# A change to a kernel

A Trainium2 kernel in Tile. Each change is traced through the code before it is run; then its result is given, and at the end why.

## The inputs

From the reference program:

~~~python
D_MODEL = 1024
BATCH = 1
SEQ = 256
DEPTH = 1
CHUNK = 64
MIX_WIDTH = D_MODEL
CONV_WIDTH = MIX_WIDTH // 2
CONV_KSIZE = 31
RW_WIDTH = MIX_WIDTH - CONV_WIDTH
RW_HEAD_DIM = 64
RW_HEADS = RW_WIDTH // RW_HEAD_DIM
LORA_W = 64
LORA_A = 64
LORA_G = 128
RW_PROJ = 3 * RW_WIDTH + LORA_W + LORA_A + LORA_G
IN_PROJ = 2 * CONV_WIDTH + RW_PROJ
PEER_HEADS = 8
PEER_NKEYS = 128
PEER_TOPK = 16
PEER_QDIM = 256
PEER_N_EXPERTS = PEER_NKEYS * PEER_NKEYS
PEER_TOKEN_BLOCK = 128
ALPHA = (2.0 * DEPTH) ** 0.25
BETA = (8.0 * DEPTH) ** -0.25
LN_EPS = 1e-5
GN_EPS = 64e-5
MEM_LEN = 256
HEAD_DIM = 64
EPS = 1e-6
CONV_CH = D_MODEL // 4
MOBA_WIDTH = D_MODEL // 2
N_MOBA_HEADS = MOBA_WIDTH // HEAD_DIM
GLA_WIDTH = D_MODEL // 4
N_GLA_HEADS = 4
GLA_DV = GLA_WIDTH // N_GLA_HEADS
GLA_DK = GLA_DV // 2
GLA_KEY_WIDTH = N_GLA_HEADS * GLA_DK
GLA_GATE_RANK = 16
GLA_GATE_NORMALIZER = 16.0
GLA_CHUNK = 64
MOBA_BLOCK = 256
MOBA_TOPK = 3
MOBA_QCHUNK = 32
CONV_K = 3
N_XATTN_HEADS = 4
def setup_inputs(seed=0):
    out = dict(first_inputs(seed))
    for name, value in second_inputs(seed + 1).items():
        if name != "x":
            out[name + "_2"] = value
    return out
def setup_inputs(seed=0):
    import zlib
    import numpy as np
    out = dict(_drawn_inputs(seed))
    spreads = {}
    factors = {'cond_b': 3.762,
     'conv_b': 6.8,
     'conv_ln_g': 8.0,
     'conv_ln_b': 8.0,
     'rw_w2': 8.0,
     'rw_a0': 8.0,
     'rw_kk': 8.0,
     'rw_ka': 7.241,
     'rw_rk': 3.635,
     'rw_lnx_g': 8.0,
     'rw_lnx_b': 8.0,
     'sc_conv_b_2': 6.086,
     'gla_b_gate_2': 8.0,
     'gla_norm_g_2': 3.992,
     'norm_xattn_g_2': 8.0,
     'norm_mem_g_2': 7.272,
     'ffn_conv_b_2': 23.459,
     'norm_ffn_g_2': 8.0}
    for name, (base, spread) in spreads.items():
        noise = np.random.default_rng([zlib.crc32(name.encode()), seed]).standard_normal(out[name].shape)
        drawn = base * np.exp(spread * noise) if base else spread * noise
        out[name] = __import__('jax').numpy.asarray(drawn.astype(out[name].dtype))
    for name, factor in factors.items():
        out[name] = (out[name] * factor).astype(out[name].dtype)
    return out
~~~

## The kernel

This version passes the check below. Parts that the changes do not touch are left out, as marked.

~~~python
import math
from contextlib import ExitStack
import numpy as np
import concourse.bass as bass
import concourse.tile as tile
from concourse import mybir
from concourse._compat import with_exitstack
F32 = mybir.dt.float32
F32R = mybir.dt.float32r
BF16 = mybir.dt.bfloat16
F16 = mybir.dt.float16
U32 = mybir.dt.uint32
AF = mybir.ActivationFunctionType
OP = mybir.AluOpType
AX = mybir.AxisListType
P = 128
T = 256
D = 1024
KC = 8
ALPHA = 2.0 ** 0.25
LN_EPS = 1e-5
GN_EPS = 64e-5
EPS = 1e-6
RES_EPS = LN_EPS / ALPHA**2
NEXP = 128
NFF = 2752
NZA = 74
NTK = 18
W2_ORDER = (0, 4, 1, 5, 2, 6, 3, 7, 24, 19, 18, 8, 9, 10, 11, 20, 21, 22, 23, 14, 15, 16, 17, 12, 13)
WO2_ORDER = (6, 7, 2, 3, 4, 5, 0, 1)
COLS = [
    ("c", 8), ("cond_b", 48), ("mu_shift", 14), ("conv_w", 124), ("conv_b", 4), ("conv_ln_g", 4),
    ("conv_ln_b", 4), ("rw_a0", 4), ("rw_kk", 4), ("rw_ka", 4), ("rw_rk", 4), ("rw_lnx_g", 4),
    ("rw_lnx_b", 4), ("ln1_g", 8), ("ln1_b", 8), ("ln2_g", 8), ("ln2_b", 8),
    ("norm_mix_g_2", 8), ("norm_xattn_g_2", 8), ("norm_mem_g_2", 8), ("norm_ffn_g_2", 8),
# ... lines 36 to 43 left out
NCOL = _o
C64 = -math.exp(-0.5)
def _consts():
    i = np.arange(P)
    parts = {}
    parts["ident"] = np.eye(P)
    parts["ones"] = np.ones((P, P))
    parts["bones"] = (i[:, None] // 64 == i[None, :] // 64) * 1.0
    mid = (i[:, None] < 64) * 1.0
    inc = (i[:, None] <= i[None, :]) * 1.0
    tri = np.concatenate([-mid, inc - mid, mid], 1)
    parts["tri_w"] = tri * np.float32(C64)
    parts["tri_g"] = tri / 16.0
    parts["msk"] = np.concatenate([i[:, None] < i[None, :], i[:, None] <= i[None, :]], 1) * 1.0
    parts["hblk"] = (i[:, None] // 32 == np.arange(T)[None, :] // 64) * 1.0
    lv = []
    for n in (1, 2, 4, 8, 16, 32, 64):
        a, b = i[:, None], i[None, :]
        lv.append((a // (2 * n) == b // (2 * n)) & (b % (2 * n) >= n) & (a % (2 * n) < n))
    parts["lvl"] = np.concatenate(lv, 1) * 1.0
    parts["eps"] = np.broadcast_to(np.array([LN_EPS, GN_EPS, EPS, RES_EPS])[None, :], (P, 4))
    parts["iota"] = np.broadcast_to(i[None, :], (P, P)) * 1.0
    parts["iota16"] = np.broadcast_to(np.arange(16)[None, :], (P, 16)) * 1.0
    tt = np.concatenate([i, i + P])
    rel = np.arange(T)[None, :] - tt[:, None]
    rel = np.where(rel <= 0, rel, -1.0e9)
    parts["rel"] = np.concatenate([rel[:P, :P], rel[P:]], 1)
    group = {"ident": 0, "ones": 0, "bones": 0, "eps": 0, "tri_w": 1, "msk": 1, "lvl": 1, "iota": 2, "iota16": 2}
    off, arrs = {}, ([], [], [], [])
    for k, v in parts.items():
        w = group.get(k, 3)
        off[k] = (w, sum(a.shape[1] for a in arrs[w]), v.shape[1])
        arrs[w].append(v.astype(np.float32))
    return off, [np.ascontiguousarray(np.concatenate(a, 1)) for a in arrs]
CONST_OFF, CONST = _consts()
def _col(v):
    v = np.asarray(v).reshape(-1)
    return v.reshape(-1, P).T
def _blocks(w):
    k, n = w.shape
    return np.ascontiguousarray(w.reshape(k // P, P, n // P, P).transpose(2, 1, 0, 3).reshape(n // P, P, k))
def _host(i):
    i = {k: np.asarray(v) for k, v in i.items()}
    a = {}
    a["xT"] = np.ascontiguousarray(i["x"][0].T.reshape(KC, P, T).transpose(1, 0, 2))
    a["memT"] = np.ascontiguousarray(i["mem_2"][0].T.reshape(KC, P, T).transpose(1, 0, 2))
    a["c_row"] = np.ascontiguousarray(np.broadcast_to(i["c"], (P, D)))
    fcw, fcb = i["ffn_conv_w_2"][0], i["ffn_conv_b_2"][0]
    order = np.concatenate([np.arange(0, 21 * P), np.arange(NFF, NFF + 21 * P), np.arange(21 * P, NFF), np.arange(NFF + 21 * P, 2 * NFF)])
    src = {
        "conv_w": i["conv_w"].reshape(31, 4, P).transpose(1, 0, 2).reshape(-1),
        "sc_conv_w_2": i["sc_conv_w_2"][0].reshape(3, 2, P).transpose(1, 0, 2).reshape(-1),
        "gla_norm_g_2": np.concatenate([i["gla_norm_g_2"][0], i["gla_norm_g_2"][0]]),
        "ffn_conv_w_2": fcw[:, order].reshape(3, 43, P).transpose(1, 0, 2).reshape(-1),
        "ffn_conv_b_2": fcb[order],
    }
    a["cols"] = np.ascontiguousarray(np.concatenate([_col(src.get(n, i[n])) for n, _ in COLS], 1))
    a["consts0"], a["consts1"], a["consts2"], a["consts3"] = CONST
    pairs = [j for b in range(8) for j in (b, 8 + b)] + list(range(16, 48))
    a["cond"] = i["cond_w"].T.reshape(48, P, D)[pairs].transpose(1, 0, 2)
    w = i["w_in"]
    wr = w[:, 1024:]
    cv = [_blocks(w[:, n * P : (n + 1) * P]) for b in (2, 3, 0) for n in (4 + b, b)]
    head = np.concatenate([wr[:, 1536:], wr[:, 512:1024], w[:, 5 * P : 6 * P], w[:, P : 2 * P]], 1)
    a["w_in"] = np.concatenate([head.reshape(KC, P, D), _blocks(wr[:, :512]), _blocks(wr[:, 1024:1536])] + cv, 0)
    a["w2"] = np.concatenate([i["rw_w2"], i["rw_w0"][None, :]], 0)
    a["a2"] = np.ascontiguousarray(i["rw_a2"])
    a["g2"] = np.ascontiguousarray(i["rw_g2"])
# ... lines 112 to 126 left out
    wd = i["ffn_w_down_2"][0]
    a["w_down"] = np.concatenate([wd, wd[21 * P:]], 0).reshape(22, P, D)
    return {k: np.ascontiguousarray(v) for k, v in a.items()}
def r3(ap, b):
    return ap.rearrange("p (b t) -> p b t", b=b)
@with_exitstack
def body(ctx: ExitStack, tc: tile.TileContext, A: dict, out: bass.AP):
    nc = tc.nc
    pe, act, dve, pool, sp = nc.tensor, nc.scalar, nc.vector, nc.gpsimd, nc.sync
    cp = ctx.enter_context(tc.tile_pool(name="cp", bufs=1))
    wp = ctx.enter_context(tc.tile_pool(name="wp", bufs=1))
    pp = ctx.enter_context(tc.tile_pool(name="pp", bufs=8, space=bass.MemoryType.PSUM))
    def bank(name="bk"):
        return pp.tile([P, 512], F32, tag="bk", name=name)
    cols = cp.tile([P, NCOL], F32, name="cols")
    cst = [cp.tile(CONST[0].shape, F32, name="cst0"), None, cp.tile(CONST[2].shape, F32, name="cst2"), None]
    def col(name, j=0, n=1):
        o = COL0[name] + j
        return cols[:, o : o + n]
    def con(name):
        w, o, n = CONST_OFF[name]
        return cst[w][:, o : o + n]
    xres = cp.tile([P, KC, T], F32, name="xres")
# ... lines 150 to 153 left out
    ident, ones, bones = con("ident"), con("ones"), con("bones")
    mod = cp.tile([P, 48], F32, name="mod")
    omu = cp.tile([P, 14], F32, name="omu")
    def wraw(src):
        t = wp.tile([P, D], F32, tag="wraw", name="wraw", bufs=3)
        sp.dma_start(t, src)
        return t
    def wsplit(raw, sub=None):
        hi = wp.tile([P, D], F32R, tag="whi", name="whi", bufs=3)
        lo = wp.tile([P, D], F32R, tag="wlo", name="wlo", bufs=3)
        act.activation(hi, raw, AF.Copy)
        (sub or dve).tensor_tensor(lo, raw, hi, op=OP.subtract)
        return hi, lo
    def wload(src, sub=None):
        return wsplit(wraw(src), sub)
    def mm3(wh, wl, job):
        for k, (o, ahi, alo, first, last) in enumerate(job):
            w = wh[:, k * P : (k + 1) * P]
            pe.matmul(o, w, ahi, start=first, stop=False)
            pe.matmul(o, w, alo, start=False, stop=False)
        for k, (o, ahi, alo, first, last) in enumerate(job):
            pe.matmul(o, wl[:, k * P : (k + 1) * P], ahi, start=False, stop=last)
# ... lines 176 to 185 left out
    def ahead():
        key = next(seq)
        if key:
            n, j = key
            cur.append((key, wload(A[n][j], pool if j % 2 and (n == "wq" or n == "u" and j < 2 * NTK) else dve)))
    def take(key):
        got, w = cur.pop(0)
        assert got == key, (got, key)
        return w
    def project(n, j, o, ahi, alo):
        mm3(*take((n, j)), [(o, ahi[:, k], alo[:, k], k == 0, k == KC - 1) for k in range(KC)])
        ahead()
    def kjob(acc, ahi, alo, first, last):
        return [(accv(acc, b), ahi, alo, first and b % 2 == 0, last and b % 2 == 1) for b in range(KC)]
    def project_k(n, j, acc, ahi, alo, first, last):
        mm3(*take((n, j)), kjob(acc, ahi, alo, first, last))
        ahead()
    def accv(acc, b):
        return acc[b // 2][:, (b % 2) * T : (b % 2) * T + T]
    def rms_split(x3, gname, hi, lo, sq, b):
        g = col(gname, b)
        act.activation(hi[:, b], x3[:, b], AF.Copy, scale=g)
        dve.scalar_tensor_tensor(lo[:, b], x3[:, b], g, hi[:, b], op0=OP.mult, op1=OP.subtract)
        act.activation(sq[:, b], x3[:, b], AF.Square)
    def rms_scale(sq, rs):
        ps = bank()
        colsum(ps[:, :T], ones, sq, KC)
        rsqrt_(rs, ps[:, :T], 1.0 / D, EPS)
    def evac(dst, ps, rs):
        dve.tensor_tensor(dst, ps, rs, op=OP.mult)
    def hs(h):
        return slice((h % 2) * 64, (h % 2) * 64 + 64)
    def asplit(hi, lo, x):
        act.activation(hi, x, AF.Copy)
        dve.tensor_tensor(lo, x, hi, op=OP.subtract)
    def bc(ap, n):
        return ap[:, None, :].to_broadcast([P, n, ap.shape[-1]])
    EPSC = {LN_EPS: 0, GN_EPS: 1, EPS: 2, RES_EPS: 3}
    def rsqrt_(o, src, scale, eps):
        e = con("eps")[:, EPSC[eps] : EPSC[eps] + 1] if eps else 0.0
        act.activation(o, src, AF.Ln, scale=scale, bias=e)
        act.activation(o, o, AF.Exp, scale=-0.5)
    def colsum(o, lhs, x3, n):
        for b in range(n):
            pe.matmul(o, lhs, x3[:, b], start=b == 0, stop=b == n - 1)
    def layer_norm(pl, x3, xc, sq, n, nm, eps=LN_EPS):
        ps = bank()
        colsum(ps[:, :T], ones, x3, n)
        mean = pl.tile([P, T], F32, tag="ln_mean", name=f"mean_{nm}")
        act.activation(mean, ps[:, :T], AF.Copy, scale=1.0 / (n * P))
        ps2 = bank()
        for b in range(n):
            dve.tensor_tensor(xc[:, b], x3[:, b], mean, op=OP.subtract)
            act.activation(sq[:, b], xc[:, b], AF.Square)
            pe.matmul(ps2[:, :T], ones, sq[:, b], start=b == 0, stop=b == n - 1)
        rstd = pl.tile([P, T], F32, tag="ln_rstd", name=f"rstd_{nm}")
        rsqrt_(rstd, ps2[:, :T], 1.0 / (n * P), eps)
        return rstd
    def modmul(w, b, c_row, junk):
        dve.scalar_tensor_tensor(junk, w, 1.0, c_row, op0=OP.mult, op1=OP.mult, accum_out=mod[:, b : b + 1])
    def modblk(b, c_row, junk):
        modmul(wraw(A["cond"][:, b]), b, c_row, junk)
    def modfin(b0, n, one):
        m = mod[:, b0 : b0 + n]
        if one:
            dve.scalar_tensor_tensor(m, m, 1.0, col("cond_b", b0, n), op0=OP.add, op1=OP.add)
        else:
            dve.tensor_tensor(m, m, col("cond_b", b0, n), op=OP.add)
    dr = ctx.enter_context(tc.tile_pool(name="dr", bufs=1, space=bass.MemoryType.DRAM))
    xk_d = dr.tile([P, 2, T], F32, name="xk_d")
    xv_d = dr.tile([P, 2, T], F32, name="xv_d")
    c0 = ExitStack()
    ph0 = c0.enter_context(tc.tile_pool(name="ph0", bufs=1))
    with ExitStack() as c1:
        pa = c1.enter_context(tc.tile_pool(name="pa", bufs=1))
        def tl(shape, name, tag=None, dt=F32, bufs=1):
            return (ph0 if tag in ("X3", "X4") else pa).tile(shape, dt, tag=tag or name, name=name, bufs=bufs)
        c_row = tl([P, D], "c_row")
        sp.dma_start(c_row, A["c_row"])
        act.activation(c_row, c_row, AF.Silu)
        junk = tl([P, D], "junk", dt=BF16)
        cw4 = tl([P, 4, D], "cw", "AR")
        pair, raws = [], []
        def pair_load():
            k = len(pair)
            src = A["cond"][:, 2 * k : 2 * k + 2]
            if k < 4:
# ... lines 273 to 288 left out
        for _ in range(KC):
# ... lines 290 to 297 left out
        def keep_warm(n):
            ps = bank("warm")
            for _ in range(n):
                pe.matmul(ps, zw[:, 0:P], zw, start=True, stop=True)
# ... lines 302 to 309 left out
        ps = bank()
# ... lines 311 to 314 left out
        ps = bank()
# ... lines 316 to 325 left out
        def mods(b):
            modmul(pair[b][0], b, c_row, junk)
            modmul(pair[b][1], 8 + b, c_row, junk)
            modfin(b, 1, False)
            modfin(8 + b, 1, True)
        mods(0)
        for b in range(KC):
            dve.tensor_tensor(xc[:, b], xc[:, b], rstd, op=OP.mult)
            act.activation(xc[:, b], xc[:, b], AF.Identity, scale=mod[:, 8 + b : 9 + b], bias=mod[:, b : b + 1])
            for k, (o, x, _, first, last) in enumerate(kjob(acc, xc[:, b], None, b == 0, b == KC - 1)):
                pe.matmul(o, raws[b][:, k * P : (k + 1) * P], x, start=first, stop=last)
            if b + 1 < KC:
                mods(b + 1)
            asplit(ahi[:, b], alo[:, b], xc[:, b])
        pool.tensor_scalar(omu, col("mu_shift", 0, 14), -1.0, 1.0, op0=OP.mult, op1=OP.add)
        sp.dma_start(w2, A["w2"])
        sp.dma_start(a2[64:P, :], A["a2"])
        ahead()
        ahead()
        sp.dma_start(cst[1], A["consts1"])
        sp.dma_start(g2, A["g2"])
        sp.dma_start(cst[2], A["consts2"])
        ug = tl([P, 4, 30 + T], "ug")
        yc = tl([P, 4, T], "yc")
        pool.memset(ug[:, :, 0:30], 0.0)
        taps = []
        def proj(blk):
            ps = bank()
            project("w_in", blk, ps[:, :T], ahi, alo)
            return ps[:, :T]
        def conv_in(b, gate, val):
            sgt = tl([P, T], "sgt")
            act.activation(sgt, gate(), AF.Sigmoid)
            dve.tensor_tensor(ug[:, b, 30:], val(), sgt, op=OP.mult)
            taps.extend((b, j) for j in range(31))
        def conv(n, on_dve=False):
            for _ in range(min(n, len(taps))):
                b, j = taps.pop(0)
                w, u = col("conv_w", b * 31 + j), ug[:, b, j : j + T]
                if j == 0:
                    act.activation(yc[:, b], u, AF.Identity, scale=w, bias=col("conv_b", b))
                elif on_dve:
                    dve.scalar_tensor_tensor(yc[:, b], u, w, yc[:, b], op0=OP.mult, op1=OP.add)
                else:
                    tp = tl([P, T], "tp", bufs=2)
                    act.activation(tp, u, AF.Copy, scale=w)
                    pool.tensor_tensor(yc[:, b], yc[:, b], tp, op=OP.add)
        def shifted(ps, mu_j, dst):
            act.activation(dst, ps, AF.Copy, scale=omu[:, mu_j : mu_j + 1])
            dve.scalar_tensor_tensor(dst[:, 1:], ps[:, : T - 1], col("mu_shift", mu_j), dst[:, 1:], op0=OP.mult, op1=OP.add)
        X1 = tl([P, 2, 4, T], "X1")
        X2 = tl([P, 2, 4, T], "X2")
        X3 = tl([P, 2, 4, T], "X3", "X3")
# ... lines 379 to 387 left out
        vT = tl([P, 4, T], "vT")
# ... lines 389 to 393 left out
        AR = tl([P, 2, 4, 2, 2, P], "AR")
        for pr in range(2):
            pool.memset(AR[64 - pr * 64 : P - pr * 64, pr], 0.0)
        def c2(t3):
            return t3.rearrange("p h (c t) -> p h c t", c=2)
        def bsum(x3):
            o = [bank(), bank()]
            for j in range(2):
                pe.matmul(o[j], bones, x3[:, 2 * j : 2 * j + 2], start=True, stop=True)
            return o
        R0, V0 = 8, 12
# ... lines 405 to 415 left out
            ps = bank()
            pe.matmul(ps, th[:, tb * P : (tb + 1) * P], w2, start=True, stop=True)
            act.activation(sg[:, tb], ps, AF.Sigmoid)
        conv(2)
        shifted(proj(R0 + 1), 1, rT[:, 1])
        for hp in range(4):
            ps = bank()
            pe.matmul(ps[:, :T], a2[:, hp * P : (hp + 1) * P], wdad, start=True, stop=True)
            act.activation(aT[:, hp], ps[:, :T], AF.Sigmoid, bias=col("rw_a0", hp))
        conv(2)
        shifted(proj(R0 + 2), 2, rT[:, 2])
        for hp in range(4):
            act.activation(t1[:, hp], kT[:, hp], AF.Square, scale=col("rw_kk", hp))
        conv(2)
        ss = bsum(t1)
        for j in range(2):
            dve.tensor_scalar(t1[:, 2 * j : 2 * j + 2], r3(ss[j], 2), 1e-24, None, op0=OP.max)
        act.activation(t1, t1, AF.Ln)
        act.activation(t1, t1, AF.Exp, scale=-0.5)
        shifted(proj(R0 + 3), 3, rT[:, 3])
        def decays(hp):
            ps = bank()
            for tb in range(2):
                pe.matmul(ps[:, tb * 130 : tb * 130 + 130], sg[:, tb, hp * P : (hp + 1) * P], con("tri_w"), start=True, stop=True)
            pv = ps[:, 0:260].rearrange("p (t n) -> p t n", t=2)
            act.activation(Pf[:, hp], pv, AF.Exp)
            act.activation(iP[:, hp].rearrange("p (t n) -> p t n", t=2), pv[:, :, 1:129], AF.Exp, scale=-1.0)
        decays(0)
        conv(2)
        shifted(proj(V0), 8, vT[:, 0])
        decays(1)
        decays(2)
        conv(2)
        for hp in range(4):
            dve.scalar_tensor_tensor(kk[:, hp], kT[:, hp], col("rw_kk", hp), t1[:, hp], op0=OP.mult, op1=OP.mult)
        shifted(proj(V0 + 1), 9, vT[:, 1])
        decays(3)
        dve.tensor_tensor(bT, kk, aT, op=OP.mult)
        conv(3)
        dve.tensor_tensor(bT, bT, iP, op=OP.mult)
        conv(3)
        conv_in(2, lambda: proj(16), lambda: proj(17))
        for pr in range(2):
            dve.scalar_tensor_tensor(AR[hs(pr), pr, :, :, 0], c2(kk)[hs(pr)], -1.0, Ppr[hs(pr)], op0=OP.mult, op1=OP.mult)
        conv(6)
        shifted(proj(V0 + 2), 10, vT[:, 2])
        dve.tensor_tensor(AR[hs(0), 0, :, :, 1], c2(rT)[hs(0)], Pin[hs(0)], op=OP.mult)
        conv(3)
        shifted(proj(V0 + 3), 11, vT[:, 3])
        dve.tensor_tensor(AR[hs(1), 1, :, :, 1], c2(rT)[hs(1)], Pin[hs(1)], op=OP.mult)
        conv(3)
        oka = tl([P, 4], "oka")
        pool.tensor_scalar(oka, col("rw_ka", 0, 4), -1.0, 1.0, op0=OP.mult, op1=OP.add)
        for hp in range(4):
            dve.tensor_scalar(t2[:, hp], aT[:, hp], col("rw_ka", hp), oka[:, hp : hp + 1], op0=OP.mult, op1=OP.add)
        dve.tensor_tensor(kT, kT, t2, op=OP.mult)
        conv_in(3, lambda: proj(18), lambda: proj(19))
        dve.tensor_tensor(ktT, kT, iP, op=OP.mult)
        conv(6)
        for hp in range(4):
            dve.scalar_tensor_tensor(kT[:, hp], rT[:, hp], col("rw_rk", hp), kT[:, hp], op0=OP.mult, op1=OP.mult)
        conv_in(0, lambda: proj(20), lambda: proj(21))
        conv(6)
        for hp in range(4):
            ps = bank()
            pe.matmul(ps[:, :T], g2[:, hp * P : (hp + 1) * P], gd, start=True, stop=True)
# ... lines 482 to 484 left out
        for j in range(2):
            dve.tensor_tensor(bon[:, 2 * j : 2 * j + 2], r3(bns[j], 2), vT[:, 2 * j : 2 * j + 2], op=OP.mult)
        AB = tl([P, 16, 2, P], "ABt", "AB")
        AK = tl([P, 16, 2, P], "AKt", "AK")
        mskb = con("msk")[:, None, :].to_broadcast([P, 2, 256])
        def amat(src, dst, u0):
            ps = bank()
            for uu in range(2):
                u = u0 + uu
                tb, h = u // 8, u % 8
                pe.matmul(ps[:, uu * T : (uu + 1) * T], src[:, h // 2, tb * P : (tb + 1) * P], AR[:, h % 2, h // 2, tb].rearrange("p a t -> p (a t)"), start=True, stop=True)
            dve.tensor_tensor(dst[:, u0 : u0 + 2].rearrange("p u a t -> p u (a t)"), r3(ps, 2), mskb, op=OP.mult)
        TT = tl([P, 16, P], "TT", "X1")
        TN = tl([P, 16, P], "TN", "X2")
        W = tl([P, 16, P], "W", "X3")
        idb = ident[:, None, :].to_broadcast([P, 4, P])
        offs = {}
        def gsl(g):
            return slice(g * 4, g * 4 + 4)
        def lv_off(li, g):
            off = tl([P, 4, P], "off", bufs=4)
            lv = con("lvl")[:, li * P : li * P + P]
            pool.tensor_tensor(off, AB[:, gsl(g), 0, :], lv[:, None, :].to_broadcast([P, 4, P]), op=OP.mult)
            offs[li, g] = off
        def lv0(g):
            off = offs[0, g]
            dve.tensor_tensor(TT[:, gsl(g)], off, idb, op=OP.add)
            ps = bank()
            for uu in range(4):
                pe.matmul(ps[:, uu * P : (uu + 1) * P], off[:, uu], ident, start=True, stop=True)
            dve.tensor_tensor(TN[:, gsl(g)], r3(ps, 4), idb, op=OP.add)
        def lvW(li, g):
            off = offs.pop((li, g))
            ps = bank()
            for uu in range(4):
                pe.matmul(ps[:, uu * P : (uu + 1) * P], off[:, uu], TN[:, g * 4 + uu], start=True, stop=True)
            act.activation(W[:, gsl(g)], r3(ps, 4), AF.Copy)
            if li < 6:
                lv_off(li + 1, g)
        def lvD(li, g):
            if li < 6:
                ps2 = bank()
                for uu in range(4):
                    pe.matmul(ps2[:, uu * P : (uu + 1) * P], TT[:, g * 4 + uu], W[:, g * 4 + uu], start=True, stop=True)
                dve.tensor_tensor(TN[:, gsl(g)], TN[:, gsl(g)], r3(ps2, 4), op=OP.add)
            ps1 = bank()
            for uu in range(4):
                pe.matmul(ps1[:, uu * P : (uu + 1) * P], W[:, g * 4 + uu], TT[:, g * 4 + uu], start=True, stop=True)
            dve.tensor_tensor(TT[:, gsl(g)], TT[:, gsl(g)], r3(ps1, 4), op=OP.add)
        vN = tl([P, 2, 512], "vN")
        bN = tl([P, 512], "bN")
        kN = tl([P, 512], "kN")
        RH0 = tl([P, 8, 64], "RH0")
        RH1 = tl([P, 8, 2, 64], "RH1")
        def to_tok(srcs, dst):
            ps = bank()
            for hp in range(4):
                pe.transpose(ps[:, hp * P : (hp + 1) * P], srcs(hp), ident)
            act.activation(dst, ps, AF.Copy)
        def akv(g):
            ps = bank()
            tb = g // 2
            for uu in range(4):
                u = g * 4 + uu
                hp = (u % 8) // 2
                pe.matmul(ps[:, uu * P : (uu + 1) * P], AK[:, u, 0], vN[:, tb, hp * P : (hp + 1) * P], start=True, stop=True)
            h0 = (g % 2) * 4
            for pr in range(2):
# ... lines 553 to 558 left out
        def side():
            for u0 in range(0, 16, 2):
                amat(ktT, AK, u0)
                yield
            for tb in range(2):
                to_tok(lambda hp: vT[:, hp, tb * P : (tb + 1) * P], vN[:, tb])
                yield
            to_tok(lambda hp: bT[:, hp, 0:P], bN)
            yield
            to_tok(lambda hp: ktT[:, hp, 0:P], kN)
            yield
            for pr in range(2):
                ps = bank()
                for hp in range(4):
                    pe.transpose(ps[:, hp * P : (hp + 1) * P], AR[:, pr, hp, 1, 0], ident)
                act.activation(RH1.rearrange("p (h r) x n -> p r h x n", r=2)[:, pr, :, 0], ps.rearrange("p (h r n) -> p r h n", h=4, r=2)[:, pr], AF.Copy)
                yield
            for g in range(4):
                akv(g)
                yield
        for u0 in range(0, 16, 4):
            amat(bT, AB, u0)
            amat(bT, AB, u0 + 2)
            lv_off(0, u0 // 4)
        sd = side()
        for g in range(4):
            next(sd)
            lv0(g)
            lv_off(1, g)
            conv(2)
            conv(2, True)
        mrest = iter(range(16, 40))
        todo = [(li, g) for li in range(1, 7) for g in range(4)]
        lvW(*todo[0])
        for k, (li, g) in enumerate(todo):
            if k + 1 < len(todo):
                lvW(*todo[k + 1])
            lvD(li, g)
            next(sd, None)
            conv(2)
            conv(3, True)
            if k % 2:
                modblk(next(mrest), c_row, junk)
            if k == 16:
                conv(len(taps))
                xcc, sqc = tl([P, 4, T], "xcc", "vT"), tl([P, 4, T], "sqc", "ug")
                rstdc = layer_norm(pa, yc, xcc, sqc, 4, "conv")
                ychi, yclo = tl([P, 4, T], "ychi", "yc", F32R), tl([P, 4, T], "yclo", "ug", F32R)
                for b in range(4):
                    dve.tensor_tensor(xcc[:, b], xcc[:, b], rstdc, op=OP.mult)
                    act.activation(xcc[:, b], xcc[:, b], AF.Silu, scale=col("conv_ln_g", b), bias=col("conv_ln_b", b))
                    asplit(ychi[:, b], yclo[:, b], xcc[:, b])
        for b in mrest:
            modblk(b, c_row, junk)
        modfin(16, 8, False)
        dve.tensor_scalar(mod[:, 16:24], mod[:, 16:24], 1.0 / ALPHA, None, op0=OP.mult)
        modfin(24, 8, False)
        modfin(32, 8, True)
        HG = tl([P, 16, 2, 64], "HG", "X4")
# ... lines 618 to 636 left out
        ps = bank()
# ... lines 638 to 644 left out
        QT = tl([P, 4, P], "QT", "RH1")
        ps = bank()
# ... lines 647 to 660 left out
        ps = bank()
# ... lines 662 to 698 left out
        def memkv(b):
            ps = bank()
            project("xwkv", b, ps[:, :T], m_s[:, 0], m_s[:, 1])
            evac(xk[:, b] if b < 2 else xv[:, b - 2], ps[:, :T], mrs)
# ... lines 703 to 732 left out
    with ExitStack() as c2:
        ph = c2.enter_context(tc.tile_pool(name="ph", bufs=1))
        hkT = ph.tile([P, 3, T], F32, name="hkT")
        ZGa = ph.tile([P, NZA, T], F32, name="ZGa")
        zgb = []
        ck = ExitStack()
        pk = ck.enter_context(tc.tile_pool(name="pk", bufs=1))
        vals = pk.tile([P, 2, 2, 8, 16], F32, name="vals")
        idxs = pk.tile([P, 2, 2, 8, 16], U32, name="idxs")
        io16 = pk.tile([P, 16], BF16, name="io16")
        act.activation(io16, con("iota16"), AF.Copy)
        def top16(x, scr, v, i):
            dve.max(v[:, 0:8], x)
            dve.match_replace(scr, v[:, 0:8], x, -3.0e38)
            dve.max_index(i[:, 0:8], v[:, 0:8], x)
            dve.max(v[:, 8:16], scr)
            dve.max_index(i[:, 8:16], v[:, 8:16], scr)
        stage = {}
        def query(h):
            q = pk.tile([P, 2, T], F32, tag="q", name="q", bufs=2)
# ... lines 753 to 756 left out
            ky = pk.tile([P, 2, P], F32, tag="ky", name="ky", bufs=2)
# ... lines 758 to 762 left out
            s_ = pk.tile([P, 2, 2, P], F32, tag="s_", name="s_", bufs=3)
            act.activation(s_.rearrange("p a b n -> p (a b n)"), ps, AF.Copy)
            stage[h] = s_
        def topk_steps():
            for h in range(8):
                for tb in range(2):
                    for half in range(2):
                        scr = pk.tile([P, P], F32, tag="scr", name="scr", bufs=2)
                        top16(stage[h][:, tb, half], scr, vals[:, tb, half, h], idxs[:, tb, half, h])
                        yield
            for tb in range(2):
                cand = pk.tile([P, 8, 16, 16], F32, tag="k8a", name="cand")
                v1, v2 = vals[:, tb, 0], vals[:, tb, 1]
                sh = [P, 8, 16, 16]
                sc = pk.tile([P, 8, 16], F32, tag="sc", name="sc")
                ci = pk.tile([P, 8, 16], U32, tag="ci", name="ci")
                for h in range(8):
                    pool.tensor_tensor(cand[:, h], v1[:, h, :, None].to_broadcast(sh[:1] + sh[2:]), v2[:, h, None, :].to_broadcast(sh[:1] + sh[2:]), op=OP.add)
                    scr2 = pk.tile([P, T], F32, tag="scr2", name="scr2", bufs=2)
                    top16(cand[:, h].rearrange("p a b -> p (a b)"), scr2, sc[:, h], ci[:, h])
                    yield
                ex = pk.tile([P, 8, 16], F32, tag="ex", name="ex")
                sm = pk.tile([P, 8, 1], F32, tag="sm", name="sm")
# ... lines 786 to 792 left out
                for half in range(2):
                    ab = pk.tile([P, 8, 16], U32, tag="ab", name="ab", bufs=2)
# ... lines 795 to 798 left out
                    abf = pk.tile([P, 8, 16], BF16, tag="abf", name="abf", bufs=2)
                    dve.tensor_copy(abf, ab)
                    ib = pk.tile([P, 8, 16], BF16, tag="ib", name="ib", bufs=2)
                    dve.tensor_copy(ib, idxs[:, tb, half])
                    eq = pk.tile([P, 8, 16, 16], BF16, tag="eq", name="eq")
# ... lines 804 to 807 left out
                    sel = pk.tile([P, 8, 16], F32, tag="sel", name="sel", bufs=2)
# ... lines 809 to 822 left out
        def gate_octet(to, nj):
            sh = [P, 4, P, 2]
            tsl = slice(to * 8, to * 8 + 8)
            def tok2(ap):
                return ap[:, tsl].rearrange("p (q r) -> p q r", r=2)[:, :, None, :].to_broadcast(sh)
            ga, gb, gh = (pg.tile(sh, F16, tag="g1h", name=n, bufs=5) for n in ("ga", "gb", "gh"))
# ... lines 829 to 849 left out
        def u_pair(jp, nt):
            ps = bank()
            for jj in range(2):
                project("u", 2 * jp + jj, ps[:, jj * T : (jj + 1) * T], hhi, hlo)
            j = 2 * jp
            dst = ZGa[:, j : j + 2] if j < NZA else zgb[0][:, j - NZA : j - NZA + 2]
            z = r3(ps, 2)
            if nt < T:
                act.activation(dst[:, :, nt:], z[:, :, nt:], AF.Gelu)
            if nt:
                act.activation(z[:, :, :nt], z[:, :, :nt], AF.Gelu)
                dve.tensor_tensor(dst[:, :, :nt], dst[:, :, :nt], z[:, :, :nt], op=OP.mult)
# ... lines 862 to 865 left out
        for _ in steps:
            pass
        ck.close()
        pz = c2.enter_context(tc.tile_pool(name="pz", bufs=1))
        ZGb = pz.tile([P, NEXP - NZA, T], F32, name="ZGb")
        zgb.append(ZGb)
        cg = ExitStack()
        pg = cg.enter_context(tc.tile_pool(name="pg", bufs=1))
        ghl = pg.tile([P, 2, T], F16, name="ghl")
        act.activation(ghl[:, 0], hkT[:, 0], AF.Copy, scale=2.0**15)
        dve.scalar_tensor_tensor(ghl[:, 1], hkT[:, 0], 2.0**15, ghl[:, 0], op0=OP.mult, op1=OP.subtract)
        i16 = pg.tile([P, 2, T], F16, name="i16")
        act.activation(i16, hkT[:, 1:3], AF.Copy)
        io2 = pg.tile([P, P, 2], F16, name="io2")
# ... lines 880 to 888 left out
        pv = c2.enter_context(tc.tile_pool(name="pv", bufs=1))
        c_row, junk = pv.tile([P, D], F32, name="c_row2"), pv.tile([P, D], BF16, name="junk2")
        act.dma_start(c_row, A["c_row"])
        y2 = [[bank() for _ in range(2)] for _ in range(2)]
        def down_v(j, zh, zl):
            wh, wl = take(("v", j))
            first, last = j == 0, j == NEXP - 1
            for k, (z, w) in enumerate(((zh, wh), (zl, wh), (zh, wl))):
                for tb in range(2):
                    for half in range(2):
                        pe.matmul(y2[tb][half], z[:, tb * P : (tb + 1) * P], w[:, half * 512 : half * 512 + 512], start=first and k == 0, stop=last and k == 2)
            ahead()
        for g in range(NEXP // 4):
            tg = ("X3", "X4")[g % 2]
            zs = ph0.tile([P, 2, 4, T], F32R, tag=tg, name="zs")
# ... lines 904 to 916 left out
        y2s = ph0.tile([P, 2, 2, 512], F32, tag="X3", name="y2s")
# ... lines 918 to 930 left out
    with ExitStack() as c3:
        pb = c3.enter_context(tc.tile_pool(name="pb", bufs=1))
        cst[3] = pb.tile(CONST[3].shape, F32, name="cst3")
        act.dma_start(cst[3], A["consts3"])
        xc = pb.tile([P, KC, T], F32, tag="b8a", name="xc_ln2")
        sq = pb.tile([P, KC, T], F32, tag="b8b", name="sq_ln2")
        rstd = layer_norm(pb, xres, xc, sq, KC, "ln2", RES_EPS)
        hi = pb.tile([P, KC, T], F32R, tag="hi", name="hi")
        lo = pb.tile([P, KC, T], F32R, tag="lo", name="lo")
        sq2 = pb.tile([P, KC, T], F32, tag="b8b", name="sq_mix")
# ... lines 941 to 950 left out
        rs = pb.tile([P, T], F32, tag="rs", name="rs", bufs=2)
        rms_scale(sq2, rs)
        rs8 = pb.tile([P, T], F32, tag="rs8", name="rs8")
        dve.tensor_scalar(rs8, rs, 0.125, None, op0=OP.mult)
        def pblk(j):
            ps = bank()
            project("w_in_2", j, ps[:, :T], hi, lo)
            return ps[:, :T]
        def t3(n, name, w=T, dt=F32, tag=None, bufs=1):
            return pb.tile([P, n, w], dt, tag=tag or name, name=name, bufs=bufs)
        mq = pb.tile([P, 2, 4, T], F32, name="mq")
        xq = pb.tile([P, 2, 2, T], F32, name="xq")
# ... lines 963 to 965 left out
        kdm = pb.tile([P, 4, T], F32, name="kdm")
# ... lines 967 to 972 left out
        gg = pb.tile([17, P], F32, name="gg")
        act.dma_start(gg, A["gg"])
        lra = pb.tile([17, T], F32, name="lra")
# ... lines 976 to 980 left out
        def tok(src, n, dst):
            ps = bank()
            for b in range(n):
                pe.transpose(ps[:, b * P : (b + 1) * P], src(b), ident)
            act.activation(dst, ps[:, : n * P], AF.Copy)
        mvN = t3(2, "mvN", 512)
        S = t3(8, "S", 384)
        rel = con("rel")
        mx, sm = t3(8, "mx", 2), t3(8, "sm", 2)
        HALF = ((0, slice(0, P)), (1, slice(P, 384)))
        def mo_qk(i):
            ps = pblk(i) if i else pq[0]
            for pr in range(2):
                dve.tensor_tensor(mq[hs(pr), pr, i], ps[hs(pr)], rs8[hs(pr)], op=OP.mult)
            evac(mk[:, i], pblk(4 + i) if i else pq[1], rs)
# ... lines 996 to 1008 left out
        def mo_pv(hp):
            po = bank()
            pTs = []
            for h in (2 * hp, 2 * hp + 1):
# ... lines 1013 to 1015 left out
                pT = pb.tile([P, 384], F32, tag="pT", name="pT", bufs=2)
# ... lines 1017 to 1026 left out
        kdN = pb.tile([P, P], F32, name="kdN")
        gvN = t3(2, "gvN")
        AT = pb.tile([P, 2, 4, P], F32, name="AT")
        Sg = pb.tile([P, T], F32, name="Sg")
        gsc = pb.tile([P, 1], F32, name="gsc")
        oT, osq = t3(2, "oT"), t3(2, "osq")
        def gla_decay():
            dve.tensor_copy(lra[0:16, :], lr[0:16, 0])
            ps = bank()
            for tb in range(2):
                pe.matmul(ps[:, tb * P : (tb + 1) * P], lra[:, tb * P : (tb + 1) * P], gg, start=True, stop=True)
            z = r3(ps[:, :T], 2)
            dve.tensor_scalar(la, z, 0.0, None, op0=OP.min)
            dve.scalar_tensor_tensor(e1, la, 2.0, z, op0=OP.mult, op1=OP.subtract)
            act.activation(e1, e1, AF.Exp)
            act.activation(e1, e1, AF.Ln, bias=1.0)
            dve.tensor_tensor(la, la, e1, op=OP.subtract)
# ... lines 1044 to 1056 left out
        def gla_att():
            tok(lambda b: kd[:, 0], 1, kdN)
            for tb in range(2):
                tok(lambda b: gv_[:, b, tb * P : (tb + 1) * P], 2, gvN[:, tb])
                ps = bank()
                for h in range(4):
                    pe.matmul(ps[:, h * P : (h + 1) * P], kdm[:, h, tb * P : (tb + 1) * P], qd[:, tb], start=True, stop=True)
                dve.tensor_copy(AT[:, tb], r3(ps, 4))
                pool.affine_select(AT[:, tb], AT[:, tb], pattern=[[0, 4], [1, P]], compare_op=OP.is_ge, fill=0.0, base=0, channel_multiplier=-1)
            ps = bank()
            pe.matmul(ps[:, :T], kdN, gvN[:, 0], start=True, stop=True)
            dve.scalar_tensor_tensor(Sg, ps[:, :T], gsc, con("hblk"), op0=OP.mult, op1=OP.mult)
        def gla_out():
            po = bank()
            for h in range(4):
                for tb in range(2):
                    o0 = (h // 2) * T + tb * P
                    pe.matmul(po[hs(h), o0 : o0 + P], gvN[:, tb, h * 64 : h * 64 + 64], AT[:, tb, h], start=True, stop=True)
            act.activation(oT, r3(po, 2), AF.Copy)
            po = bank()
            for hp in range(2):
                pe.matmul(po[:, hp * P : (hp + 1) * P], Sg[:, hp * P : (hp + 1) * P], qd[:, 1], start=True, stop=True)
            dve.tensor_tensor(oT[:, :, P:], oT[:, :, P:], r3(po[:, :T], 2), op=OP.add)
            act.activation(osq, oT, AF.Square)
        def gla_norm():
            ps = bank()
            pe.matmul(ps, bones, osq, start=True, stop=True)
            rsqrt_(osq, r3(ps, 2), 1.0 / 64, EPS)
            dve.scalar_tensor_tensor(oT, oT, col("gla_norm_g_2"), osq, op0=OP.mult, op1=OP.mult)
            dve.tensor_tensor(oT, oT, go, op=OP.mult)
            asplit(yhi[:, 6:8], ylo[:, 6:8], oT)
        def sconv():
            dve.tensor_tensor(chh[:, :, 2:], chh[:, :, 2:], cc, op=OP.mult)
            for b in range(2):
                act.activation(cc[:, b], chh[:, b, 0:T], AF.Identity, scale=col("sc_conv_w_2", b * 3), bias=col("sc_conv_b_2", b))
                for j in (1, 2):
                    dve.scalar_tensor_tensor(cc[:, b], chh[:, b, j : j + T], col("sc_conv_w_2", b * 3 + j), cc[:, b], op0=OP.mult, op1=OP.add)
                dve.tensor_tensor(cc[:, b], cc[:, b], cb[:, b], op=OP.mult)
                asplit(yhi[:, b], ylo[:, b], cc[:, b])
# ... lines 1096 to 1133 left out
        hi = pb.tile([P, KC, T], F32R, tag="hi", name="hi")
        lo = pb.tile([P, KC, T], F32R, tag="lo", name="lo")
        sq = pb.tile([P, KC, T], F32, tag="b8b", name="sq_xa")
        rs = pb.tile([P, T], F32, tag="rs", name="rs", bufs=2)
# ... lines 1138 to 1144 left out
        rs8 = pb.tile([P, T], F32, tag="rs8", name="rs8")
        dve.tensor_scalar(rs8, rs, 0.125, None, op0=OP.mult)
        xo_hi, xo_lo = t3(2, "xo_hi", dt=F32R), t3(2, "xo_lo", dt=F32R)
        XS = t3(8, "XS", 384, tag="S").rearrange("p (h t) n -> p h t n", t=2)[:, :, :, 0:T]
        mx2, sm2 = t3(4, "mx2", 2), t3(4, "sm2", 2)
        def xa_s(h):
            for tb in range(2):
                ps = bank()
                pe.matmul(ps[:, :T], xq[:, h % 2, h // 2, tb * P : (tb + 1) * P], xk[:, h // 2], start=True, stop=True)
                dve.tensor_reduce(mx2[:, h, tb : tb + 1], ps[:, :T], axis=AX.X, op=OP.max, negate=True)
                act.activation(XS[:, h, tb], ps[:, :T], AF.Exp, bias=mx2[:, h, tb : tb + 1], accum_out=sm2[:, h, tb : tb + 1])
            dve.reciprocal(sm2[:, h], sm2[:, h])
            for tb in range(2):
                dve.tensor_scalar(XS[:, h, tb], XS[:, h, tb], sm2[:, h, tb : tb + 1], None, op0=OP.mult)
        def xa_pv(hp):
            po = bank()
            xps = []
            for h in (2 * hp, 2 * hp + 1):
                xpT = pb.tile([P, 2, T], F32, tag="xpT", name="xpT", bufs=2)
# ... lines 1164 to 1183 left out
        hi = pb.tile([P, KC, T], F32R, tag="hi", name="hi")
        lo = pb.tile([P, KC, T], F32R, tag="lo", name="lo")
        sq = pb.tile([P, KC, T], F32, tag="b8b", name="sq_ffn")
        rs = pb.tile([P, T], F32, tag="rs", name="rs", bufs=2)
# ... lines 1188 to 1191 left out
        def up(blk):
            ps = bank()[:, :T]
            project("w_up", blk, ps, hi, lo)
            return ps
        def conv_blk(blk, ps):
            u_ = pb.tile([P, T], F32, tag="fu", name="fu", bufs=4)
            evac(u_, ps, rs)
            y_ = pb.tile([P, T], F32, tag="fy", name="fy", bufs=4)
            w0, w1, w2_ = (col("ffn_conv_w_2", blk * 3 + j) for j in range(3))
            act.activation(y_, u_, AF.Identity, scale=w2_, bias=col("ffn_conv_b_2", blk))
            dve.scalar_tensor_tensor(y_[:, 1:], u_[:, : T - 1], w1, y_[:, 1:], op0=OP.mult, op1=OP.add)
            dve.scalar_tensor_tensor(y_[:, 2:], u_[:, : T - 2], w0, y_[:, 2:], op0=OP.mult, op1=OP.add)
            return y_
        def down(k, fh, fl):
            project_k("w_down", k, acc, fh, fl, k == 0, k == 21)
        pend = []
        for k in range(22):
            fh = pb.tile([P, T], F32R, tag="fh", name="fh", bufs=4)
            fl = pb.tile([P, T], F32R, tag="fl", name="fl", bufs=4)
# ... lines 1211 to 1217 left out
            else:
                y_ = conv_blk(42, up(42))
                ya = pb.tile([P, T], F32, tag="fy", name="fy", bufs=4)
                yg = pb.tile([P, T], F32, tag="fy", name="fy", bufs=4)
# ... lines 1222 to 1235 left out
        sq = pb.tile([P, KC, T], F32, tag="b8b", name="sq_fin")
        ps = bank()
# ... lines 1238 to 1240 left out
        rs = pb.tile([P, T], F32, tag="rs", name="rs_fin", bufs=2)
        rsqrt_(rs, ps[:, :T], 1.0 / D, EPS)
        o8 = pb.tile([P, KC, T], F32, tag="b8a", name="o8")
# ... lines 1244 to 1252 left out
def kernel(**inputs):
# ... lines 1254 to 1257 left out
    for name, a in _host(inputs).items():
        arrays[f"in_{name}_dram"] = a
        A[name] = nc.dram_tensor(f"in_{name}_dram", a.shape, mybir.dt.from_np(a.dtype), kind="ExternalInput").ap()
    o = nc.dram_tensor("out_0_dram", (P, KC, T), F32, kind="ExternalOutput").ap()
# ... lines 1262 to 1267 left out
~~~

## The check

Each version is built for the chip and then run in the instruction-level simulator with its race detector on. The run must end, and the outputs must be finite and agree with the reference within bounds. A version can fail by a data race, a semaphore race, a deadlock, NaN or inf, wrong values, a read of memory that it has not written, or a refusal by the build. The simulator fills memory that was never written with NaN and refuses most reads of bytes that still belong to an earlier tile. Tile gives a tile its slot at its first write; tiles of one tag take their slots in the order in which the code first writes them, while other ready work may be reordered; a deadlock over slots is found when the kernel is built.

## Change 1, to the kernel above

~~~diff
--- before.py
+++ after.py
@@ -26,10 +26,11 @@
 NFF = 2752
 NZA = 74
 NTK = 18
+UW = 30 + 256 + 1
 W2_ORDER = (0, 4, 1, 5, 2, 6, 3, 7, 24, 19, 18, 8, 9, 10, 11, 20, 21, 22, 23, 14, 15, 16, 17, 12, 13)
 WO2_ORDER = (6, 7, 2, 3, 4, 5, 0, 1)
 COLS = [
-    ("c", 8), ("cond_b", 48), ("mu_shift", 14), ("conv_w", 124), ("conv_b", 4), ("conv_ln_g", 4),
+    ("c", 8), ("cond_b", 48), ("mu_shift", 14), ("conv_w", 128), ("conv_b", 4), ("conv_ln_g", 4),
     ("conv_ln_b", 4), ("rw_a0", 4), ("rw_kk", 4), ("rw_ka", 4), ("rw_rk", 4), ("rw_lnx_g", 4),
     ("rw_lnx_b", 4), ("ln1_g", 8), ("ln1_b", 8), ("ln2_g", 8), ("ln2_b", 8),
     ("norm_mix_g_2", 8), ("norm_xattn_g_2", 8), ("norm_mem_g_2", 8), ("norm_ffn_g_2", 8),
@@ -61,6 +62,7 @@
         a, b = i[:, None], i[None, :]
         lv.append((a // (2 * n) == b // (2 * n)) & (b % (2 * n) >= n) & (a % (2 * n) < n))
     parts["lvl"] = np.concatenate(lv, 1) * 1.0
+    parts["m32"] = (i[:, None] % 32 == np.arange(32)[None, :]) * 1.0
     parts["eps"] = np.broadcast_to(np.array([LN_EPS, GN_EPS, EPS, RES_EPS])[None, :], (P, 4))
     parts["iota"] = np.broadcast_to(i[None, :], (P, P)) * 1.0
     parts["iota16"] = np.broadcast_to(np.arange(16)[None, :], (P, 16)) * 1.0
@@ -68,7 +70,7 @@
     rel = np.arange(T)[None, :] - tt[:, None]
     rel = np.where(rel <= 0, rel, -1.0e9)
     parts["rel"] = np.concatenate([rel[:P, :P], rel[P:]], 1)
-    group = {"ident": 0, "ones": 0, "bones": 0, "eps": 0, "tri_w": 1, "msk": 1, "lvl": 1, "iota": 2, "iota16": 2}
+    group = {"ident": 0, "ones": 0, "bones": 0, "eps": 0, "tri_w": 1, "msk": 1, "lvl": 1, "m32": 1, "iota": 2, "iota16": 2}
     off, arrs = {}, ([], [], [], [])
     for k, v in parts.items():
         w = group.get(k, 3)
@@ -91,7 +93,7 @@
     fcw, fcb = i["ffn_conv_w_2"][0], i["ffn_conv_b_2"][0]
     order = np.concatenate([np.arange(0, 21 * P), np.arange(NFF, NFF + 21 * P), np.arange(21 * P, NFF), np.arange(NFF + 21 * P, 2 * NFF)])
     src = {
-        "conv_w": i["conv_w"].reshape(31, 4, P).transpose(1, 0, 2).reshape(-1),
+        "conv_w": np.concatenate([i["conv_w"], np.zeros((1, 512), np.float32)], 0).reshape(8, 4, 4, 4, 32).transpose(2, 3, 0, 1, 4).reshape(-1),
         "sc_conv_w_2": i["sc_conv_w_2"][0].reshape(3, 2, P).transpose(1, 0, 2).reshape(-1),
         "gla_norm_g_2": np.concatenate([i["gla_norm_g_2"][0], i["gla_norm_g_2"][0]]),
         "ffn_conv_w_2": fcw[:, order].reshape(3, 43, P).transpose(1, 0, 2).reshape(-1),
@@ -252,6 +254,7 @@
         else:
             dve.tensor_tensor(m, m, col("cond_b", b0, n), op=OP.add)
     dr = ctx.enter_context(tc.tile_pool(name="dr", bufs=1, space=bass.MemoryType.DRAM))
+    ug_d = [dr.tile([P, UW], F32, name=f"ug_d{b}") for b in range(4)]
     xk_d = dr.tile([P, 2, T], F32, name="xk_d")
     xv_d = dr.tile([P, 2, T], F32, name="xv_d")
     c0 = ExitStack()
@@ -345,10 +348,10 @@
         sp.dma_start(cst[1], A["consts1"])
         sp.dma_start(g2, A["g2"])
         sp.dma_start(cst[2], A["consts2"])
-        ug = tl([P, 4, 30 + T], "ug")
+        ug = tl([P, 4, UW], "ug")
         yc = tl([P, 4, T], "yc")
         pool.memset(ug[:, :, 0:30], 0.0)
-        taps = []
+        pool.memset(ug[:, :, UW - 1 :], 0.0)
         def proj(blk):
             ps = bank()
             project("w_in", blk, ps[:, :T], ahi, alo)
@@ -356,20 +359,25 @@
         def conv_in(b, gate, val):
             sgt = tl([P, T], "sgt")
             act.activation(sgt, gate(), AF.Sigmoid)
-            dve.tensor_tensor(ug[:, b, 30:], val(), sgt, op=OP.mult)
-            taps.extend((b, j) for j in range(31))
-        def conv(n, on_dve=False):
-            for _ in range(min(n, len(taps))):
-                b, j = taps.pop(0)
-                w, u = col("conv_w", b * 31 + j), ug[:, b, j : j + T]
-                if j == 0:
-                    act.activation(yc[:, b], u, AF.Identity, scale=w, bias=col("conv_b", b))
-                elif on_dve:
-                    dve.scalar_tensor_tensor(yc[:, b], u, w, yc[:, b], op0=OP.mult, op1=OP.add)
-                else:
-                    tp = tl([P, T], "tp", bufs=2)
-                    act.activation(tp, u, AF.Copy, scale=w)
-                    pool.tensor_tensor(yc[:, b], yc[:, b], tp, op=OP.add)
+            dve.tensor_tensor(ug[:, b, 30 : 30 + T], val(), sgt, op=OP.mult)
+            sp.dma_start(ug_d[b], ug[:, b])
+            i = len(stack)
+            us = cv[:, (i % 2) * UC : (i % 2 + 1) * UC].rearrange("p (q t) -> p q t", q=4)
+            for k in range(4):
+                sp.dma_start(us[32 * k : 32 * k + 32], ug_d[b].rearrange("(q c) x -> c q x", q=4)[:, :, k : k + 28 + T])
+            stack[b] = (us, cv[:, 2 * UC : 2 * UC + 1024].rearrange("p (j c) -> p j c", c=32) if i % 2 else tl([P, 32, 32], "wd", "RH1"))
+        UC = 4 * (28 + T)
+        cv = tl([P, 4096], "cv", "AK")
+        stack = {}
+        def conv(b):
+            us, wd = stack[b]
+            wc = col("conv_w", b * 32, 32)
+            pool.tensor_tensor(wd, con("m32")[:, None, :].to_broadcast([P, 32, 32]), wc[:, :, None].to_broadcast([P, 32, 32]), op=OP.mult)
+            ps = bank()
+            for j in range(8):
+                for q in range(4):
+                    pe.matmul(ps[32 * q : 32 * q + 32, 0:T], wd[:, q * 8 + j], us[:, q, 4 * j : 4 * j + T], start=j == 0, stop=j == 7)
+            act.activation(yc[:, b], ps[:, 0:T], AF.Identity, bias=col("conv_b", b))
         def shifted(ps, mu_j, dst):
             act.activation(dst, ps, AF.Copy, scale=omu[:, mu_j : mu_j + 1])
             dve.scalar_tensor_tensor(dst[:, 1:], ps[:, : T - 1], col("mu_shift", mu_j), dst[:, 1:], op0=OP.mult, op1=OP.add)
@@ -416,17 +424,14 @@
             ps = bank()
             pe.matmul(ps, th[:, tb * P : (tb + 1) * P], w2, start=True, stop=True)
             act.activation(sg[:, tb], ps, AF.Sigmoid)
-        conv(2)
         shifted(proj(R0 + 1), 1, rT[:, 1])
         for hp in range(4):
             ps = bank()
             pe.matmul(ps[:, :T], a2[:, hp * P : (hp + 1) * P], wdad, start=True, stop=True)
             act.activation(aT[:, hp], ps[:, :T], AF.Sigmoid, bias=col("rw_a0", hp))
-        conv(2)
         shifted(proj(R0 + 2), 2, rT[:, 2])
         for hp in range(4):
             act.activation(t1[:, hp], kT[:, hp], AF.Square, scale=col("rw_kk", hp))
-        conv(2)
         ss = bsum(t1)
         for j in range(2):
             dve.tensor_scalar(t1[:, 2 * j : 2 * j + 2], r3(ss[j], 2), 1e-24, None, op0=OP.max)
@@ -441,29 +446,23 @@
             act.activation(Pf[:, hp], pv, AF.Exp)
             act.activation(iP[:, hp].rearrange("p (t n) -> p t n", t=2), pv[:, :, 1:129], AF.Exp, scale=-1.0)
         decays(0)
-        conv(2)
         shifted(proj(V0), 8, vT[:, 0])
         decays(1)
         decays(2)
-        conv(2)
         for hp in range(4):
             dve.scalar_tensor_tensor(kk[:, hp], kT[:, hp], col("rw_kk", hp), t1[:, hp], op0=OP.mult, op1=OP.mult)
         shifted(proj(V0 + 1), 9, vT[:, 1])
         decays(3)
         dve.tensor_tensor(bT, kk, aT, op=OP.mult)
-        conv(3)
         dve.tensor_tensor(bT, bT, iP, op=OP.mult)
-        conv(3)
         conv_in(2, lambda: proj(16), lambda: proj(17))
+        conv(1)
         for pr in range(2):
             dve.scalar_tensor_tensor(AR[hs(pr), pr, :, :, 0], c2(kk)[hs(pr)], -1.0, Ppr[hs(pr)], op0=OP.mult, op1=OP.mult)
-        conv(6)
         shifted(proj(V0 + 2), 10, vT[:, 2])
         dve.tensor_tensor(AR[hs(0), 0, :, :, 1], c2(rT)[hs(0)], Pin[hs(0)], op=OP.mult)
-        conv(3)
         shifted(proj(V0 + 3), 11, vT[:, 3])
         dve.tensor_tensor(AR[hs(1), 1, :, :, 1], c2(rT)[hs(1)], Pin[hs(1)], op=OP.mult)
-        conv(3)
         oka = tl([P, 4], "oka")
         pool.tensor_scalar(oka, col("rw_ka", 0, 4), -1.0, 1.0, op0=OP.mult, op1=OP.add)
         for hp in range(4):
@@ -471,11 +470,10 @@
         dve.tensor_tensor(kT, kT, t2, op=OP.mult)
         conv_in(3, lambda: proj(18), lambda: proj(19))
         dve.tensor_tensor(ktT, kT, iP, op=OP.mult)
-        conv(6)
         for hp in range(4):
             dve.scalar_tensor_tensor(kT[:, hp], rT[:, hp], col("rw_rk", hp), kT[:, hp], op0=OP.mult, op1=OP.mult)
+        conv(2)
         conv_in(0, lambda: proj(20), lambda: proj(21))
-        conv(6)
         for hp in range(4):
             ps = bank()
             pe.matmul(ps[:, :T], g2[:, hp * P : (hp + 1) * P], gd, start=True, stop=True)
@@ -485,7 +483,6 @@
         for j in range(2):
             dve.tensor_tensor(bon[:, 2 * j : 2 * j + 2], r3(bns[j], 2), vT[:, 2 * j : 2 * j + 2], op=OP.mult)
         AB = tl([P, 16, 2, P], "ABt", "AB")
-        AK = tl([P, 16, 2, P], "AKt", "AK")
         mskb = con("msk")[:, None, :].to_broadcast([P, 2, 256])
         def amat(src, dst, u0):
             ps = bank()
@@ -535,7 +532,6 @@
         bN = tl([P, 512], "bN")
         kN = tl([P, 512], "kN")
         RH0 = tl([P, 8, 64], "RH0")
-        RH1 = tl([P, 8, 2, 64], "RH1")
         def to_tok(srcs, dst):
             ps = bank()
             for hp in range(4):
@@ -582,11 +578,12 @@
             lv_off(0, u0 // 4)
         sd = side()
         for g in range(4):
-            next(sd)
             lv0(g)
             lv_off(1, g)
-            conv(2)
-            conv(2, True)
+            if g % 2 == 0:
+                conv(3 - g * 3 // 2)
+        AK = tl([P, 16, 2, P], "AKt", "AK")
+        RH1 = tl([P, 8, 2, 64], "RH1")
         mrest = iter(range(16, 40))
         todo = [(li, g) for li in range(1, 7) for g in range(4)]
         lvW(*todo[0])
@@ -595,12 +592,9 @@
                 lvW(*todo[k + 1])
             lvD(li, g)
             next(sd, None)
-            conv(2)
-            conv(3, True)
             if k % 2:
                 modblk(next(mrest), c_row, junk)
-            if k == 16:
-                conv(len(taps))
+            if k == 6:
                 xcc, sqc = tl([P, 4, T], "xcc", "vT"), tl([P, 4, T], "sqc", "ug")
                 rstdc = layer_norm(pa, yc, xcc, sqc, 4, "conv")
                 ychi, yclo = tl([P, 4, T], "ychi", "yc", F32R), tl([P, 4, T], "yclo", "ug", F32R)
~~~

### Trace

1. Hunks in order.
 - `UW` = 287. `conv_w` goes from 124 to 128 columns, so `cols` grows by 16 bytes a partition.
 - `m32` [128, 32] joins constant group 1; `_host` reorders `conv_w` and adds a zero tap.
 - Four DRAM tiles `ug_d0..3` [128, 287].
 - `ug` is widened by one column per block, with a second memset for that column.
 - `conv_in` stores `ug[:, b]` to DRAM and loads four shifted copies into `cv` (tag "AK"). `conv(b)` builds `wd` on Pool, runs 32 matmuls into one bank, and writes `yc` by ScalarE.
 - The old tap-wise `conv` calls and tag "tp" go. `conv(1)`, `conv(2)`, `conv(3)`, `conv(0)` come in.
 - `AK` and `RH1` are allocated after the `lv0` loop; `next(sd)` leaves that loop.
 - `xcc`/`sqc`/`layer_norm` move from k == 16 to k == 6.

2. Weight layout. The padded array is [32, 512], reshaped (j 8, k 4, b 4, q 4, c 32) and transposed to (b, q, j, k, c). `_col` then puts tap 4j+k of channel 128b+32q+c at column b*32+q*8+j, partition 32k+c. `col("conv_w", b * 32, 32)` with `wd[:, q * 8 + j]` reads that column. The line agrees, provided `conv_w` arrives as (31, 512); its drawing is not printed.

3. Data layout. `us` partition 32k+c, row q, column t holds `ug[32q+c, k+t]`. The matmul reads 4j+t, so the element is `ug[32q+c, 4j+k+t]`, which is tap 4j+k. For j=0, k=0 it starts at 0; for j=3, k=2 it is tap 14; for j=7, k=3 the last index is 28+3+255 = 286 = UW-1, which `pool.memset(ug[:, :, UW - 1 :], 0.0)` writes. The slice `k : k + 28 + T` ends at 287 for k=3. All reads are in bounds and written.

4. PSUM groups in `conv`. Four accumulation groups share one bank, at partitions 0, 32, 64, 96, each opened by `start=j == 0`. Does the second start clear the first? The Trainium skill states that the cleared zero region is the bank times the quadrants written, and that groups in different quadrants are independent. Each q owns one quadrant, and 96 is a legal column start. No fault.

5. Reuse of `cv`. `i = len(stack)`. The printed calls are `conv_in(2)`, `conv_in(3)`, `conv_in(0)`; block 1 must come from left-out lines, since `conv(1)` uses `stack[1]`. With i = 0, 1, 2, 3 for blocks 1, 2, 3, 0, half 0 serves blocks 1 and 3, half 1 serves 2 and 0. Program order is conv_in(2), conv(1), conv_in(3), conv(2), conv_in(0), conv(3), conv(0). Each overwrite follows the reading conv. `2*UC+1024` = 3296 ≤ 4096. The g loop gives `3 - 0` = 3 at g=0 and `3 - 6//2` = 0 at g=2, so `yc` is filled for all four blocks.

6. `wd` under tag "RH1": 1024 floats, as `RH1` has. It is first written in `conv(1)`, then in `conv(3)`, then by `RH1` in `side()`. Each earlier tile has all its readers before the next first write. Pool operands are all in SBUF.

7. DRAM tiles. Do four `ug_d` share one slot? `cst` is already built in a list with names `cst0` and `cst2` in a bufs=1 pool, both live, so the name serves as the tag. The load after the store is a tracked dependency between accesses of one DRAM tile.

8. Space. "tp" frees 2 × 1024 bytes of `pa`; `ug` and `m32` add about 160. `cols` adds 16 bytes to a permanent pool; the full total cannot be formed from the printed lines.

9. `side()` now advances only by `next(sd, None)`, one step per k. It has 8 + 2 + 1 + 1 + 2 + 4 = 18 yields against 24 trips, so it finishes. `AK` and `RH1` are closure names bound before the first `next`. That closes the name question.

10. When does each step of `side()` now run? `for u0 in range(0, 16, 2): amat(ktT, AK, u0)` takes k = 0..7. `to_tok(lambda hp: vT[:, hp, ...], vN[:, tb])` falls at k = 8 (tb=0) and k = 9 (tb=1). In the earlier version four steps were spent in the `lv0` loop, so these fell at k = 4 and 5, well before k == 16.

11. What takes `vT`'s slot? `if k == 6:` creates `tl([P, 4, T], "xcc", "vT")`, one buffer, the same tag as `vT`. At k = 6 seven steps have run, the last `amat(ktT, AK, 12)`. So `xcc` is first written by `dve.tensor_tensor(xc[:, b], x3[:, b], mean, ...)` in code that precedes two reads of `vT`. Can the scheduler still rescue this by running the k = 8 and 9 transposes first? The release of `vT` depends on all its accessors, those transposes included, so `xcc` has to wait for them.

12. What do the transposes need? `to_tok` starts with `ps = bank()`, tag "bk", shared by all PSUM tiles. In `layer_norm`, `ps2 = bank()` is also "bk" and its first write is `pe.matmul(ps2[:, :T], ones, sq[:, b], ...)`, where `sq[:, b]` comes from `xc[:, b]`, hence from `xcc`. Tiles of one tag are first written in code order, so the bank of `to_tok` at k = 8 may only be first written after `ps2` (k = 6), as must the banks of `lvW`/`lvD` at k = 7.

13. The chain: `ps2` first write → `sqc` → `xcc` first write → slot of `vT` → release of `vT` → transposes of k = 8 and 9 → their banks → after `ps2`. That is a cycle. The eight buffers of "bk" do not help, because the order, not the count, blocks it.

14. `sqc` and `yclo` under tag "ug": the readers of `ug` are the four stores, all earlier in code; `yc` is read before `ychi`. Neither adds a fault.

15. Weighing. The convolution rewrite itself holds in layout, bounds and PSUM flags. The certain fault is the moved layer norm at k == 6, ahead of `vT`'s last reads now at k = 8 and 9. It holds on every schedule and is met while slots are assigned, before any simulation. Were the builder to hand over the slot anyway, the late transposes would read bytes of `xcc`, a weaker possibility. Forecast: a deadlock over slots found at build.

Verdict before the run: it deadlocks (chance of passing: 4 in 100).

### Result

The version deadlocked.

~~~text
DeadlockException: Deadlock detected!
Tile memT_2252 (needed by I-2253, InstDMACopy from kernel.py::683) is waiting for a slot of tag 'X3' of pool 'ph0' (bufs=1); all of that tag's slots are held by W_1049.
Tile off_1436 (needed by I-1437, InstTensorTensor from kernel.py::504) is waiting for a slot of tag 'off' (without tag= or offset=, a tile's tag is its name) of pool 'pa' (bufs=4); all of that tag's slots are held by off_1291, off_1318, off_1342, off_1369.
Tile xcc_1387 (needed by I-1397, InstTensorTensor from kernel.py::240) is waiting for a slot of tag 'vT' of pool 'pa' (bufs=1); all of that tag's slots are held by vT_378.
Tile whi_2023 (needed by I-2025, InstActivation from kernel.py::166) is waiting for a slot of tag 'whi' (without tag= or offset=, a tile's tag is its name) of pool 'wp' (bufs=3); all of that tag's slots are held by whi_1017, whi_1993, whi_985.
Tile wraw_2148 (needed by I-2149, InstDMACopy from kernel.py::161) is waiting for a slot of tag 'wraw' (without tag= or offset=, a tile's tag is its name) of pool 'wp' (bufs=3); all of that tag's slots are held by wraw_2021, wraw_2059, wraw_2098.
If the tiles on a line above must be live at the same time, raise bufs= for their tag or give some of them another tag.
  line 1256, in kernel: with tile.TileContext(nc) as tc:
~~~

## Trying a fix

Steps 10 to 13 found this fault: `xcc_1387` waits for the `vT` slot that `vT_378` holds. The `if k == 6:` line set it off. The repair is to place `xcc` after step 10's transposes; k == 9 is the earliest trip for this, since `next(sd, None)` precedes the test.

~~~diff
--- before.py
+++ after.py
@@ -595,5 +595,5 @@
             if k % 2:
                 modblk(next(mrest), c_row, junk)
-            if k == 6:
+            if k == 9:
                 xcc, sqc = tl([P, 4, T], "xcc", "vT"), tl([P, 4, T], "sqc", "ug")
                 rstdc = layer_norm(pa, yc, xcc, sqc, 4, "conv")
~~~

At k = 9 the tenth step of `side()` has emitted the last printed transpose of `vT` before `xcc` is created, so the `vT` slot can be released without any later bank, and the cycle opens. The layer norm still comes earlier than the former k == 16. No size or buffer count changes. The risks are a reader of `vT` in the left-out lines of `akv`, and a first simulated run of the new convolution with its DRAM copies and quadrant groups. A pass is likely. Chance of passing: 85 in 100.

The patched version passed the check.

The run confirms that k == 9 is late enough: the build finishes and the rewritten convolution gives right values, though the patched version was not run on a chip. The patch cures the fault. It gives up three trips of the earlier start but stays seven ahead of the old k == 16. Moving the two `to_tok` steps for `vT` to the front of `side()` would be another place, untested here. The forecast's worry about `akv` rested on left-out lines and did not come true.

## Why change 1 failed

The deciding rules come from the stated check: a tile takes its slot at its first write, and tiles of one tag are first written in code order. Before the change, four steps of `side()` ran in the `lv0` loop, so the last printed read of `vT` stood at k = 5, eleven trips before `layer_norm`. That order in the code, not the number of trips between them or the count of banks, protected these lines.

On a chip. The build stops while the instructions are being ordered, so no program exists and nothing reaches a chip.

The trace in hindsight. Steps 10 to 13 decided it and hold. The message shows the `vT` pair but lists no PSUM tile, so the bank link rests on the code and the ordering rule.

Step 7's doubt about the tile names is settled: the message says that without `tag=` or `offset=` a tile's tag is its name. The passing patched version also bears out the convolution layout, the quadrant groups in one bank, and the reuse of `cv` and "RH1". Step 5 rested on a left-out line for block 1. Step 15's alternative of late transposes reading `xcc` bytes was not run.

To carry over. When a change removes steps of a generator from one loop, recount at which trip each later step falls, and compare that with the trip at which a new tile takes over the slot that those steps still read. Then check whether the late readers first need a tile of some tag, here a PSUM bank, for which a tile earlier in the code still waits for the new tile.
